# A change to a kernel

A Trainium2 kernel in Tile for eight cores. Each change is traced through the code before it is run; then its result is given, and at the end why.

## The reference

~~~python
import math
import jax, jax.numpy as jnp
from jax import lax
import numpy as np
D_MODEL = 1024
BATCH = 1
SEQ = 2048
DEPTH = 1
CHUNK = 64
Q_BLOCK = 128
EPS = 1e-6
FOX_HEADS = 8
FOX_HD = 64
FOX_W = FOX_HEADS * FOX_HD
MLA_HEADS = 8
MLA_NOPE = 64
MLA_ROPE = 32
MLA_V = 64
Q_LORA = 256
KV_LORA = 128
ROPE_THETA = 10000.0
MLA_W = MLA_HEADS * MLA_V
MIX_W = FOX_W + MLA_W
IN_SIZES = (FOX_W, FOX_W, FOX_W, FOX_HEADS, Q_LORA, KV_LORA, MLA_ROPE)
IN_COLS = int(sum(IN_SIZES))
IN_SPLITS = [int(s) for s in np.cumsum(IN_SIZES)[:-1]]
D_FF = 4 * D_MODEL
kernel_name = "hymba_fox_mla_sqrelu_block"
def _rmsnorm(x, g):
    xf = x.astype(jnp.float32)
    y = xf * lax.rsqrt(jnp.mean(xf * xf, axis=-1, keepdims=True) + EPS)
    return (y * g.astype(jnp.float32)).astype(x.dtype)
def _rope(x, pos):
    half = x.shape[-1] // 2
    inv = ROPE_THETA ** (-jnp.arange(half, dtype=jnp.float32) / half)
    ang = pos.astype(jnp.float32)[:, None] * inv[None, :]
    cos = jnp.cos(ang).astype(x.dtype)
    sin = jnp.sin(ang).astype(x.dtype)
    x1, x2 = x[..., :half], x[..., half:]
    return jnp.concatenate([x1 * cos - x2 * sin, x2 * cos + x1 * sin], axis=-1)
def _block_sweep(q, k, v, block_bias, scale):
    b, h, s, dk = q.shape
    nb = s // Q_BLOCK
    qb = q.reshape(b, h, nb, Q_BLOCK, dk).transpose(2, 0, 1, 3, 4)
    def one(args):
        i, qi = args
        logits = jnp.einsum('bhqd,bhkd->bhqk', qi, k).astype(jnp.float32) * scale
        probs = jax.nn.softmax(logits + block_bias(i), axis=-1)
        return jnp.einsum('bhqk,bhkd->bhqd', probs.astype(v.dtype), v)
    out = lax.map(one, (jnp.arange(nb), qb))
    return out.transpose(1, 2, 0, 3, 4).reshape(b, h, s, v.shape[-1])
def _hybrid_mixer(h, pos, w_in, b_f, g_q, w_q_up, g_kv, w_kv_up, w_o):
    b, s, _ = h.shape
    p = jnp.einsum('bsd,dc->bsc', h, w_in)
    fq, fk, fv, f_logit, q_lat, kv_lat, k_rope_raw = jnp.split(p, IN_SPLITS, axis=-1)
    kpos = jnp.arange(s)
    def heads(t, nh):
        return t.reshape(b, s, nh, -1).transpose(0, 2, 1, 3)
    fq, fk, fv = heads(fq, FOX_HEADS), heads(fk, FOX_HEADS), heads(fv, FOX_HEADS)
    log_f = jax.nn.log_sigmoid((f_logit + b_f).astype(jnp.float32))
    logcum = jnp.cumsum(log_f, axis=1).transpose(0, 2, 1)
    def fox_bias(i):
        start = i * Q_BLOCK
        cq = lax.dynamic_slice_in_dim(logcum, start, Q_BLOCK, axis=2)
        qpos = start + jnp.arange(Q_BLOCK)
        mask = kpos[None, :] <= qpos[:, None]
        return jnp.where(mask, cq[..., None] - logcum[:, :, None, :], -jnp.inf)
    o_fox = _block_sweep(fq, fk, fv, fox_bias, 1.0 / math.sqrt(FOX_HD))
    cq = jnp.einsum('bsr,rc->bsc', _rmsnorm(q_lat, g_q), w_q_up)
    cq = heads(cq, MLA_HEADS)
    q_mla = jnp.concatenate([cq[..., :MLA_NOPE], _rope(cq[..., MLA_NOPE:], pos)], axis=-1)
    ckv = jnp.einsum('bsr,rc->bsc', _rmsnorm(kv_lat, g_kv), w_kv_up)
    ckv = heads(ckv, MLA_HEADS)
    k_nope, v_mla = ckv[..., :MLA_NOPE], ckv[..., MLA_NOPE:]
    k_rope = _rope(k_rope_raw, pos)[:, None]
    k_mla = jnp.concatenate(
        [k_nope, jnp.broadcast_to(k_rope, (b, MLA_HEADS, s, MLA_ROPE))], axis=-1)
    def chunk_bias(i):
        qpos = i * Q_BLOCK + jnp.arange(Q_BLOCK)
        mask = (kpos // CHUNK)[None, :] <= (qpos // CHUNK)[:, None]
        return jnp.where(mask, jnp.float32(0.0), jnp.float32(-jnp.inf))[None, None]
    o_mla = _block_sweep(q_mla, k_mla, v_mla, chunk_bias,
                         1.0 / math.sqrt(MLA_NOPE + MLA_ROPE))
    o = jnp.concatenate([o_fox, o_mla], axis=1)
    o = o.transpose(0, 2, 1, 3).reshape(b, s, MIX_W)
    return jnp.einsum('bsc,cd->bsd', o, w_o)
def setup_float32(seed: int = 0) -> dict:
    key = jax.random.key(0)
    ks = jax.random.split(key, 16)
    L = DEPTH
    def w(k, shape, fan_in):
        return jax.random.normal(k, shape, jnp.float32) * fan_in ** -0.5
    def gain(k, shape):
        return 1.0 + 0.05 * jax.random.normal(k, shape, jnp.float32)
    return {
        "x": jax.random.normal(ks[0], (BATCH, SEQ, D_MODEL), jnp.float32),
        "g_mix": gain(ks[1], (L, D_MODEL)),
        "w_in": w(ks[2], (L, D_MODEL, IN_COLS), D_MODEL),
        "b_f": 3.0 + 0.5 * jax.random.normal(ks[3], (L, FOX_HEADS), jnp.float32),
        "g_q": gain(ks[4], (L, Q_LORA)),
        "w_q_up": w(ks[5], (L, Q_LORA, MLA_HEADS * (MLA_NOPE + MLA_ROPE)), Q_LORA),
        "g_kv": gain(ks[6], (L, KV_LORA)),
        "w_kv_up": w(ks[7], (L, KV_LORA, MLA_HEADS * (MLA_NOPE + MLA_V)), KV_LORA),
        "w_o": w(ks[8], (L, MIX_W, D_MODEL), MIX_W),
        "g_mlp": gain(ks[9], (L, D_MODEL)),
        "w_ff1": w(ks[10], (L, D_MODEL, D_FF), D_MODEL),
        "w_ff2": w(ks[11], (L, D_FF, D_MODEL), D_FF),
        "g_final": gain(ks[12], (D_MODEL,)),
    }
def reference_float32(x, g_mix, w_in, b_f, g_q, w_q_up, g_kv, w_kv_up, w_o,
              g_mlp, w_ff1, w_ff2, g_final):
    pos = jnp.arange(x.shape[1])
    for l in range(DEPTH):
        h = _rmsnorm(x, g_mix[l])
        x = x + _hybrid_mixer(h, pos, w_in[l], b_f[l], g_q[l], w_q_up[l],
                              g_kv[l], w_kv_up[l], w_o[l])
        h2 = _rmsnorm(x, g_mlp[l])
        u = jnp.einsum('bsd,df->bsf', h2, w_ff1[l])
        x = x + jnp.einsum('bsf,fd->bsd', jnp.square(jax.nn.relu(u)), w_ff2[l])
    return _rmsnorm(x, g_final)
_drawn_inputs = setup_float32
def setup_float32(seed=0):
    import zlib
    import numpy as np
    out = dict(_drawn_inputs(seed))
    spreads = {}
    factors = {'g_mix': 2.825, 'g_q': 8.0, 'g_kv': 8.0, 'g_mlp': 4.827}
    for name, (base, spread) in spreads.items():
        noise = np.random.default_rng([zlib.crc32(name.encode()), seed]).standard_normal(out[name].shape)
        drawn = base * np.exp(spread * noise) if base else spread * noise
        out[name] = __import__('jax').numpy.asarray(drawn.astype(out[name].dtype))
    for name, factor in factors.items():
        out[name] = (out[name] * factor).astype(out[name].dtype)
    return out
def setup_inputs():
    return {k: jnp.asarray(v).astype(jnp.bfloat16) for k, v in setup_float32(0).items()}
def reference(**inputs):
    out = reference_float32(**{k: v.astype(jnp.float32) for k, v in inputs.items()})
    return jax.tree.map(lambda v: v.astype(jnp.bfloat16), out)
~~~

## The kernel

This version passes the check below.

~~~python
from contextlib import ExitStack
import numpy as np
import concourse.bass as bass
from concourse import mybir
from concourse.replica_groups import get_cc_xor_peer_info
F32 = mybir.dt.float32
F16 = mybir.dt.float16
BF = mybir.dt.bfloat16
ALU = mybir.AluOpType
ACT = mybir.ActivationFunctionType
AX = mybir.AxisListType
SAFE = 1e-30
GROUPS = [list(range(8))]
def input_shard_spec():
    return {}
def _consts():
    pos = np.arange(2048, dtype=np.float32)
    inv = (np.float32(10000.0) ** (-np.arange(16, dtype=np.float32) / np.float32(16))).astype(np.float32)
    ang = (pos[:, None] * inv[None, :]).astype(np.float32)
    cos, sin = np.cos(ang).astype(np.float32), np.sin(ang).astype(np.float32)
    c32 = np.concatenate([cos, cos], axis=1).T
    s32 = np.concatenate([sin, sin], axis=1).T
    csT = np.stack([np.tile(c32, (4, 1)), np.tile(s32, (4, 1))], axis=1).reshape(128, 4096)
    csR = np.concatenate([cos, cos, -sin, sin], axis=1).copy()
    ident = np.eye(128, dtype=np.float32)
    q = np.arange(128)[:, None]
    k = np.arange(128)[None, :]
    mf = np.where(k > q, -1e30, 0.0).astype(np.float32)
    mm = np.where((k // 64) > (q // 64), -1e30, 0.0).astype(np.float32)
    big = np.concatenate([ident, mf, mm], axis=1)
    a = np.arange(16) % 2 * 8 + np.arange(16) // 2
    U = (a[:, None] < a[None, :]).astype(np.float32)
    augf = np.zeros((33, 8, 2, 2, 128), np.float32)
    augf[0, :, 0], augf[1, :, 0] = -64.0, -1.0
    augf[2, :, 1], augf[3, :, 1] = 64.0, 1.0
    augf[32, :, 1] = -1.0
    augm = np.zeros((2, 8, 2, 2, 128), np.float32)
    augm[0, :, 1] = -1.0
    augm[1, :, 0, :, 0:64] = 1.0
    augm[1, :, 1, :, 64:128] = -60000.0
    augf, augm = (a.transpose(0, 2, 1, 3, 4) for a in (augf, augm))
    return csT, csR, big, U, augf.reshape(33, 4096), augm.reshape(2, 4096)
def kernel(tc, ins, outs):
    nc = tc.nc
    out = outs[0]
    csT, csR, big_np, U_np, augf_np, augm_np = _consts()
    with ExitStack() as es:
        def sb(name, bufs=1, **kw):
            return es.enter_context(tc.sbuf_pool(name=name, bufs=bufs, **kw))
        main = sb("main")
        qkp = tc.sbuf_pool(name="qk", bufs=1, side="right")
        qk = qkp.__enter__()
        ps = {
            n: es.enter_context(tc.psum_pool(name=f"ps_{n}", bufs=k)) for n, k in (("g", 4), ("a", 2), ("m", 1), ("f", 1))
        }
        PE, POOL, DVE, ACTE = (getattr(mybir.EngineType, n) for n in ("PE", "Pool", "DVE", "Activation"))
        def pt(n, shape=(128, 512), dt=F32):
            return ps[n].tile(list(shape), dt, name=n)
        turn = [0]
        def pany():
            turn[0] += 1
            return pt("gga"[turn[0] % 3])
        qkf = qk.tile([128, 2, 8, 2, 128], F16, name="QKF")
        qkm = qk.tile([128, 2, 8, 2, 128], F16, name="QKM")
        QKF, QKM = (a[:].rearrange("p w r t i -> p r w t i") for a in (qkf, qkm))
        VALL = qk.tile([128, 8, 2, 2, 65], F16, name="VALL")
        FALL = main.tile([16, 128], F32, name="FALL")
        OTA = main.tile([128, 8, 128], F16, name="OTA")
        OTB = main.tile([128, 8, 128], F16, name="OTB")
        OT = [OTA, OTB]
        YA = nc.dram_tensor("ya", [8, 128, 1024], BF)
        ccs = ExitStack()
        cc = ccs.enter_context(
            tc.collective(
                replica_groups=GROUPS,
                sems=9,
                shared_outs=[qkf[0:64], qkm[0:96], VALL[:], FALL[:], OTA[:], OTB[:], YA[:, :, :]],
            )
        )
        def after(ins, dep):
            if dep is not None:
                tc.add_manual_dep(
                    ins.ins, dep.ins.name,
                    mybir.DependencyInfo(mybir.DependencyClass.Sync, mybir.DependencyReason.DATA), reason="paced load",
                )
        d_big = nc.inline_tensor(big_np.astype(mybir.dt.np(BF)), name="cbig")
        d_U = nc.inline_tensor(U_np, name="cU")
        d_csT = nc.inline_tensor(csT, name="ccsT")
        d_csR = nc.inline_tensor(csR, name="ccsR")
        d_augf = nc.inline_tensor(augf_np.astype(np.float16), name="caugf")
        d_augm = nc.inline_tensor(augm_np.astype(np.float16), name="caugm")
        p1 = tc.sbuf_pool(name="p1", bufs=1, side="right")
        p1c = p1.__enter__()
        bigc = main.tile([128, 384], BF, name="bigc")
        win = p1c.tile([128, 8, 1960], BF, name="win")
        win_d = ins["w_in"][0].rearrange("(k p) c -> p k c", p=128)
        xs = [main.tile([128, 1024], BF, name=f"x{t}") for t in range(2)]
        gall = p1c.tile([19, 128], BF, name="gall")
        warm = p1c.tile([128, 512], BF, name="warm")
        nc.vector.memset(warm[:], 0.0)
        pid = nc.scalar.partition_id()
        for t in range(2):
            nc.scalar.dma_start(out=xs[t][:], in_=ins["x"][0, bass.ds(pid * 128 + t * 1024, 128), :])
        nc.sync.dma_start(out=bigc[:], in_=d_big[:, :])
        nc.sync.dma_start(out=gall[0:8], in_=ins["g_mix"][0].rearrange("(k p) -> k p", p=128))
        nc.sync.dma_start(out=gall[8:10], in_=ins["g_q"][0].rearrange("(k p) -> k p", p=128))
        nc.sync.dma_start(out=gall[10:11], in_=ins["g_kv"][0].rearrange("(k p) -> k p", p=128))
        nc.sync.dma_start(out=gall[11:19], in_=ins["g_mlp"][0].rearrange("(k p) -> k p", p=128))
        for k in (0, 4):
            nc.sync.dma_start(out=win[:, k:k + 4, 1536:1960], in_=win_d[:, k:k + 4, 1536:1960])
        csr = p1c.tile([128, 2, 64], F32, name="csr")
        cst = p1c.tile([128, 2, 2, 128], F32, name="cst")
        bf_ = main.tile([8, 1], F32, name="bf")
        bfh = main.tile([8, 1], BF, name="bfh")
        U = p1c.tile([16, 16], F32, name="U")
        gfin = main.tile([128, 1024], BF, name="gfin")
        pid_g = nc.gpsimd.partition_id()
        nc.gpsimd.dma_start(out=csr[:], in_=d_csR[:, :].rearrange("(t r) c -> r t c", t=2)[bass.ds(pid_g * 128, 128), :, :])
        nc.sync.dma_start(out=bfh[:], in_=ins["b_f"][0].rearrange("(k p) -> k p", p=1))
        for lo in (0, 256, 512, 768):
            nc.sync.dma_start(out=win[:, :, lo:lo + 256], in_=win_d[:, :, lo:lo + 256])
        nc.gpsimd.dma_start(
            out=cst[:].rearrange("p w t i -> p (w t) i"),
            in_=d_csT[:, :].rearrange("c (w r) -> c w r", w=4)[:, :, bass.ds(pid_g * 128, 128)],
        )
        wqr = p1c.tile([128, 2, 8, 96], BF, name="wqr")
        wkr = p1c.tile([128, 8, 2, 64], BF, name="wkr")
        wqn = p1c.tile([128, 2, 512], BF, name="wqn")
        wqp = p1c.tile([128, 2, 2, 256], BF, name="wqp")
        wkv = p1c.tile([128, 2, 8, 64], BF, name="wkv")
        nc.sync.dma_start(
            out=wqr[:].rearrange("p k h c -> p k (h c)"), in_=ins["w_q_up"][0].rearrange("(k p) c -> p k c", p=128)
        )
        nc.sync.dma_start(out=wkr[:].rearrange("p h w d -> p (h w d)"), in_=ins["w_kv_up"][0])
        nc.sync.dma_start(out=U[:], in_=d_U[:, :])
        nc.sync.dma_start(out=win[:, :, 1024:1536], in_=win_d[:, :, 1024:1536])
        nc.gpsimd.memset(qkf[96:128], 0.0)
        nc.gpsimd.memset(qkm[96:128], 0.0)
        nc.sync.dma_start(out=qkf[64:97].rearrange("p w r t i -> p (w r t i)"), in_=d_augf[:, :])
        for n, row in enumerate((96, 127)):
            nc.sync.dma_start(out=qkm[row:row + 1].rearrange("p w r t i -> p (w r t i)"), in_=d_augm[n:n + 1, :])
        idb = bigc[:, 0:128]
        maskf = bigc[:, 128:256]
        maskm = bigc[:, 256:384]
        id16 = main.tile([128, 128], F16, name="id16")
        gT = main.tile([128, 19], F32, name="gT")
        gm, glat, gml = gT[:, 0:8], gT[:, 8:11], gT[:, 11:19]
        eps = main.tile([128, 1], F32, name="eps")
        one = main.tile([128, 1], F16, name="one")
        ones16 = p1c.tile([16, 128], F32, name="ones16")
        sV = p1c.tile([128, 8, 2, 2, 65], F16, name="sV")
        wA = sb("wA")
        wo = wA.tile([128, 8, 1024], BF, name="wo")
        W1 = [wA.tile([128, 8, 1024], BF, name=f"W1_{c}") for c in range(3)]
        junk = p1c.tile([128, 1024], BF, name="junk")
        def rms(ss, n, bias=None):
            r = main.tile([128, n], F32, name="rstd", bufs=4)
            nc.scalar.activation(r[:], ss, ACT.Ln, bias=(eps if bias is None else bias)[:, 0:1])
            nc.scalar.activation(r[:], r[:], ACT.Exp, scale=-0.5)
            return r
        front = ExitStack()
        front.enter_context(tc.manual_schedule(engines={PE, POOL, DVE, ACTE}))
        wp = pt("a")
        for i in range(10):
            nc.tensor.matmul(wp[:], warm[:, 0:128], warm[:], start=True, stop=True)
        nc.gpsimd.memset(eps[:], 1e-6)
        nc.gpsimd.memset(ones16[:], 1.0)
        nc.gpsimd.memset(one[:], 1.0)
        nc.gpsimd.memset(sV[:, :, :, :, 64:65], 1.0)
        nc.vector.tensor_copy(id16[:], idb)
        nc.scalar.preload_act_table_set("natural_log_exp_and_others")
        hT = p1c.tile([128, 8, 2, 128], F16, name="hT")
        gp = pt("m", (128, 19), BF)
        nc.tensor.transpose(gp[:], gall[:], bigc[0:19, 0:19])
        drs = []
        for t in range(2):
            ss = main.tile([128, 1], F32, name="ss", bufs=4)
            part = main.tile([128, 1], F32, name="part", bufs=2)
            nc.scalar.activation(junk[:, 0:512], xs[t][:, 0:512], ACT.Square, scale=1.0 / 32, accum_out=ss[:])
            nc.vector.scalar_tensor_tensor(
                out=junk[:, 512:1024], in0=xs[t][:, 512:1024], scalar=1.0 / 1024, in1=xs[t][:, 512:1024], op0=ALU.mult,
                op1=ALU.mult, accum_out=part[:],
            )
            nc.vector.tensor_scalar(out=part[:], in0=part[:], scalar1=1e-6, scalar2=None, op0=ALU.add)
            r = rms(ss[:], 1, part)
            dr = p1c.tile([128, 128], F16, name="dr", bufs=2)
            nc.vector.tensor_scalar(out=dr[:], in0=idb, scalar1=r[:, 0:1], scalar2=None, op0=ALU.mult)
            drs.append(dr)
        for t in range(2):
            for i in range((3, 2)[t]):
                nc.tensor.matmul(wp[:], warm[:, 0:128], warm[:], start=True, stop=True)
            dr = drs[t]
            if t == 0:
                nc.vector.tensor_copy(gT[:], gp[:])
            for e in range(2):
                tp = pt("g", (128, 4, 128))
                for k in range(4):
                    nc.tensor.matmul(
                        tp[:, k, :], xs[t][:, (e * 4 + k) * 128:(e * 4 + k + 1) * 128], dr[:], start=True, stop=True
                    )
                nc.vector.tensor_tensor(
                    out=hT[:, e * 4:e * 4 + 4, t, :], in0=tp[:],
                    in1=gm[:, e * 4:e * 4 + 4].unsqueeze(2).to_broadcast([128, 4, 128]), op=ALU.mult,
                )
        def hTk(k):
            return hT[:, k].rearrange("p t i -> p (t i)")
        latT = p1c.tile([128, 3, 2, 128], F16, name="latT")
        krT = p1c.tile([128, 2, 128], F16, name="krT")
        z = p1c.tile([8, 256], F32, name="z")
        lns = []
        def latents(t):
            pl = pt("a")
            for k in range(8):
                nc.tensor.matmul(pl[:, 0:424], hT[:, k, t, :], win[:, k, 1536:1960], start=(k == 0), stop=(k == 7))
            ss = main.tile([128, 2], F32, name="ss2", bufs=2)
            nc.scalar.activation(junk[:, 0:256], pl[:, 8:264], ACT.Square, scale=1.0 / 16, accum_out=ss[:, 0:1])
            nc.scalar.activation(
                junk[:, 256:384], pl[:, 264:392], ACT.Square, scale=float(128 ** -0.5), accum_out=ss[:, 1:2]
            )
            r = rms(ss[:], 2)
            ln = p1c.tile([128, 424], F16, name="ln", bufs=2)
            t1 = p1c.tile([128, 32], F32, name="t1", bufs=2)
            t2 = p1c.tile([128, 32], F32, name="t2", bufs=2)
            nc.vector.tensor_copy(ln[:, 416:424], pl[:, 0:8])
            nc.vector.tensor_tensor(out=t1[:], in0=pl[:, 392:424], in1=csr[:, t, 0:32], op=ALU.mult)
            nc.vector.tensor_tensor(out=t2[:, 0:16], in0=pl[:, 408:424], in1=csr[:, t, 32:48], op=ALU.mult)
            nc.vector.tensor_tensor(out=t2[:, 16:32], in0=pl[:, 392:408], in1=csr[:, t, 48:64], op=ALU.mult)
            nc.vector.tensor_tensor(out=ln[:, 384:416], in0=t1[:], in1=t2[:], op=ALU.add)
            nc.vector.tensor_scalar(out=ln[:, 0:256], in0=pl[:, 8:264], scalar1=r[:, 0:1], scalar2=None, op0=ALU.mult)
            nc.vector.tensor_scalar(out=ln[:, 256:384], in0=pl[:, 264:392], scalar1=r[:, 1:2], scalar2=None, op0=ALU.mult)
            lns.append(ln)
        def latents_T(t):
            ln = lns[t]
            tp = pt("f", (128, 4, 128), F16)
            nc.tensor.transpose(tp[0:40, 3, :], ln[:, 384:424], id16[:])
            for k in range(3):
                nc.tensor.transpose(tp[:, k, :], ln[:, k * 128:(k + 1) * 128], id16[:])
            nc.vector.tensor_scalar(
                out=z[:, t * 128:(t + 1) * 128], in0=tp[32:40, 3, :], scalar1=bf_[:, 0:1], scalar2=None, op0=ALU.add
            )
            nc.vector.tensor_copy(krT[64:96, t, :], tp[0:32, 3, :])
            nc.vector.tensor_tensor(
                out=latT[:, :, t, :], in0=tp[:, 0:3, :], in1=glat.unsqueeze(2).to_broadcast([128, 3, 128]), op=ALU.mult
            )
        def latk(k):
            return latT[:, k].rearrange("p t i -> p (t i)")
        sF = p1c.tile([64, 8, 512], F16, name="sF")
        def foxqk(w, cp):
            pq = pany()
            for j in range(2):
                lo = w * 512 + (cp * 2 + j) * 128
                for k in range(8):
                    nc.tensor.matmul(
                        pq[:, j * 256:(j + 1) * 256], win[:, k, lo:lo + 128], hTk(k), start=(k == 0), stop=(k == 7)
                    )
            pv = pq[:].rearrange("p (j f) -> p j f", j=2)
            dst = sF[:, cp * 4:cp * 4 + 4, w * 256:(w + 1) * 256].rearrange("p (j e) f -> p j e f", e=2)
            nc.scalar.copy(dst[:, :, 0, :], pv[0:64])
            nc.vector.tensor_copy(dst[:, :, 1, :], pv[64:128])
        def send_qk(dst, rows, src, w, sem):
            inc = cc.remote_dma_broadcast_einops(
                dst[0:rows, w].rearrange("p r t i -> p r (t i)"), src[0:rows, :, w * 256:(w + 1) * 256],
                remote_sem=cc.sems[sem], rearrange="R p S f -> S p R f",
            )
            cc.wait_inc(cc.sems[sem], inc, acquire=[dst[0:rows, w]])
        def tok(b):
            return b % 8, b // 8
        SC = (0.125, float(96 ** -0.5))
        order = [(hd, b) for hd in range(2) for b in range(8)]
        order += [(0, 8), (0, 9), (1, 8), (0, 10), (1, 9), (0, 11), (1, 10), (0, 12), (1, 11), (0, 13), (1, 12), (0, 14),
                  (0, 15), (1, 13), (1, 14), (1, 15)]
        m16s, mxs, PTs, avs, o_sb = {}, {}, {}, {}, {}
        def s_unit(i, c, redo=False):
            hd, b = order[i]
            QK = QKF if hd == 0 else QKM
            K = 128 if hd == 0 else 127
            R, t = tok(b)
            q = QK[0:K, R, 0, t, :]
            nch = b // 4 + 1
            if c == 0:
                m16s[i] = main.tile([128, 1], F16, name="m16r" if redo else "m16", bufs=2 if redo else 8)
                if nch > 1:
                    mxs[i] = main.tile([128, 4], F32, name="mxr" if redo else "mx", bufs=2 if redo else 8)
            n = min(4, b + 1 - c * 4)
            Rc, tc_ = tok(c * 4)
            s = pt("m" if redo else "g")
            last = c == nch - 1
            if hd == 0:
                nc.tensor.matmul(
                    s[:, 0:n * 128], q, QK[0:K, Rc:Rc + n, 1, tc_, :], start=True, stop=not last, skip_group_check=True
                )
                if last:
                    nc.tensor.matmul(
                        s[:, (n - 1) * 128:n * 128], idb, maskf, start=False, stop=True, skip_group_check=True
                    )
            else:
                m = n - 1 if last else n
                if m:
                    nc.tensor.matmul(s[:, 0:m * 128], q, QK[0:K, Rc:Rc + m, 1, tc_, :], start=True, stop=True)
                if last:
                    nc.tensor.matmul(
                        s[:, m * 128:n * 128], QK[:, R, 0, t, :], QK[:, R, 1, t, :], start=True, stop=True
                    )
            dst = m16s[i][:, 0:1] if nch == 1 else mxs[i][:, c:c + 1]
            nc.vector.tensor_reduce(out=dst, in_=s[:, 0:n * 128], axis=AX.X, op=ALU.max)
            if last and nch > 1:
                nc.vector.tensor_reduce(out=m16s[i][:, 0:1], in_=mxs[i][:, 0:nch], axis=AX.X, op=ALU.max)
        near = {}
        def near_mm(b0, pool="g"):
            ts = []
            for e in range(2):
                s = pt(pool)
                for j in range(2):
                    b = b0 + e * 2 + j
                    R, t = tok(b)
                    q = QKF[:, R, 0, t, :]
                    Rp, tp = tok(max(b - 1, 0))
                    for n, (Rk, tk, diag) in enumerate(((Rp, tp, b == 0), (R, t, True))):
                        o = s[:, j * 256 + n * 128:j * 256 + n * 128 + 128]
                        nc.tensor.matmul(o, q, QKF[:, Rk, 1, tk, :], start=True, stop=not diag, skip_group_check=True)
                        if diag:
                            nc.tensor.matmul(o, idb, maskf, start=False, stop=True, skip_group_check=True)
                ts.append(s)
            return ts
        def near_max(b0, ts):
            m = near[b0] = main.tile([128, 4], F16, name="near", bufs=2)
            for e, s in enumerate(ts):
                nc.vector.tensor_reduce(
                    out=m[:, e * 2:e * 2 + 2], in_=s[:].rearrange("p (j k) -> p j k", j=2), axis=AX.X, op=ALU.max
                )
        def near_scores(b0):
            near_max(b0, near_mm(b0))
        def near_rows(b0):
            R0, t = tok(b0)
            tp = pt("m", (1, 4, 128), F16)
            for j in range(4):
                nc.tensor.transpose(tp[:, j, :], near[b0][:, j:j + 1], id16[:])
            nc.vector.tensor_copy(QKF[96:97, R0:R0 + 4, 0, t, :], tp[:])
        units = [(i, g) for i, (hd, b) in enumerate(order) for g in range(b // 4 + 1)]
        first = {}
        for u, (i, g) in enumerate(units):
            first.setdefault(i, u)
        latents(0)
        latents(1)
        nc.vector.tensor_copy(bf_[:], bfh[:])
        foxqk(0, 0)
        latents_T(0)
        for k in range(2):
            pr = wqp[:, k].rearrange("p w (h c) -> p w h c", c=32)
            nc.vector.tensor_copy(pr[:, 0], wqr[:, k, :, 64:96])
            nc.vector.tensor_scalar(
                out=pr[:, 1, :, 0:16], in0=wqr[:, k, :, 80:96], scalar1=-1.0, scalar2=None, op0=ALU.mult
            )
            nc.vector.tensor_copy(pr[:, 1, :, 16:32], wqr[:, k, :, 64:80])
        foxqk(0, 1)
        latents_T(1)
        az = p1c.tile([8, 256], F32, name="az")
        lf = p1c.tile([8, 256], F32, name="lf")
        nc.vector.scalar_tensor_tensor(out=az[:], in0=z[:], scalar=-1.0, in1=z[:], op0=ALU.mult, op1=ALU.max)
        nc.scalar.activation(az[:], az[:], ACT.Exp, scale=-1.0)
        nc.scalar.activation(az[:], az[:], ACT.Ln, bias=1.0)
        nc.vector.scalar_tensor_tensor(out=lf[:], in0=z[:], scalar=0.0, in1=az[:], op0=ALU.min, op1=ALU.subtract)
        nc.gpsimd.tensor_copy(wkv[:, 1], wkr[:, :, 1])
        for k in range(2):
            nc.gpsimd.tensor_copy(wqn[:, k].rearrange("p (h c) -> p h c", c=64), wqr[:, k, :, 0:64])
        nc.gpsimd.tensor_copy(wkv[:, 0], wkr[:, :, 0])
        inc = cc.remote_dma_broadcast_einops(
            FALL[:], lf[:], remote_sem=cc.sems[0], rearrange="R S (t i) -> S (R t) i", sizes={"t": 2}
        )
        cc.wait_inc(cc.sems[0], inc, acquire=[FALL[:]])
        sM = p1c.tile([128, 8, 512], F16, name="sM")
        nc.gpsimd.tensor_copy(
            sM[64:96, :, 256:512], krT[64:96].rearrange("p t i -> p (t i)").unsqueeze(1).to_broadcast([32, 8, 256])
        )
        send_qk(qkf, 64, sF, 0, 1)
        foxqk(1, 0)
        foxqk(1, 1)
        send_qk(qkf, 64, sF, 1, 7)
        cs = p1c.tile([16, 128], F32, name="cs")
        def cum():
            nc.vector.tensor_tensor_scan(
                out=cs[:], data0=ones16[:], data1=FALL[:], initial=0.0, op0=ALU.mult, op1=ALU.add
            )
        def forget_rows():
            po = pt("m", (128, 1))
            nc.tensor.matmul(po[0:16, :], U[:], cs[:, 127:128], start=True, stop=True)
            off = main.tile([16, 1], F32, name="off")
            nc.vector.tensor_copy(off[:], po[0:16, :])
            nc.vector.tensor_scalar(out=cs[:], in0=cs[:], scalar1=off[:, 0:1], scalar2=8.0, op0=ALU.add, op1=ALU.mult)
            cp_ = p1c.tile([64, 128], F16, name="cp")
            nc.vector.tensor_scalar(out=cp_[0:16], in0=cs[:], scalar1=1.0 / 64, scalar2=None, op0=ALU.mult)
            nc.vector.scalar_tensor_tensor(
                out=cp_[32:48], in0=cp_[0:16], scalar=-64.0, in1=cs[:], op0=ALU.mult, op1=ALU.add
            )
            for row, side, w, q in ((64, 1, 0, nc.sync), (66, 0, 0, nc.scalar), (65, 1, 1, nc.gpsimd), (67, 0, 1, nc.sync)):
                q.dma_start(
                    out=qkf[row:row + 1, side].rearrange("p r t i -> p (r t) i"), in_=cp_[w * 32:w * 32 + 16, :]
                )
        def rope_mm(c):
            pq = pany()
            for w in range(2):
                for k in range(2):
                    nc.tensor.matmul(
                        pq[:, w * 256:(w + 1) * 256], wqp[:, k, w, c * 128:(c + 1) * 128], latk(k),
                        start=(k == 0), stop=(k == 1),
                    )
            return pq
        def rope_out(c, pq):
            tab = p1c.tile([128, 2, 256], F32, name="tab", bufs=2)
            nc.vector.tensor_tensor(
                out=tab[:], in0=pq[:].rearrange("p (w f) -> p w f", w=2), in1=cst[:].rearrange("p w t i -> p w (t i)"),
                op=ALU.mult,
            )
            qr = p1c.tile([128, 256], F16, name="qr", bufs=2)
            nc.vector.tensor_tensor(out=qr[:], in0=tab[:, 0], in1=tab[:, 1], op=ALU.add)
            for j in range(4):
                nc.vector.tensor_copy(sM[64:96, c * 4 + j, 0:256], qr[j * 32:(j + 1) * 32])
        def nope_mm(src, cp):
            pk = pt("g")
            for j in range(2):
                c = cp * 2 + j
                o = pk[:, j * 256:(j + 1) * 256]
                if src == 0:
                    for k in range(2):
                        nc.tensor.matmul(o, wqn[:, k, c * 128:(c + 1) * 128], latk(k), start=(k == 0), stop=(k == 1))
                else:
                    wk = wkv[:, 0, c * 2:c * 2 + 2].rearrange("p h d -> p (h d)")
                    nc.tensor.matmul(o, wk, latk(2), start=True, stop=True)
            return pk
        def nope_out(src, cp, pk):
            pv = pk[:].rearrange("p (j f) -> p j f", j=2)
            dst = sM[0:64, cp * 4:cp * 4 + 4, src * 256:(src + 1) * 256].rearrange("p (j e) f -> p j e f", e=2)
            nc.scalar.copy(dst[:, :, 0, :], pv[0:64])
            nc.scalar.copy(dst[:, :, 1, :], pv[64:128])
        def v_fox(t):
            pv = pany()
            for k in range(8):
                nc.tensor.matmul(pv[:], hT[:, k, t, :], win[:, k, 1024:1536], start=(k == 0), stop=(k == 7))
            nc.scalar.copy(sV[:, :, 0, t, 0:64], pv[:].rearrange("p (h d) -> p h d", d=64))
        def v_mla(t):
            pv = pany()
            nc.tensor.matmul(pv[:], latT[:, 2, t, :], wkv[:, 1].rearrange("p h d -> p (h d)"), start=True, stop=True)
            nc.scalar.copy(sV[:, :, 1, t, 0:64], pv[:].rearrange("p (h d) -> p h d", d=64))
        v_fox(0)
        cum()
        forget_rows()
        v_mla(0)
        pr = [rope_mm(c) for c in range(2)]
        rope_out(0, pr[0])
        v_fox(1)
        v_mla(1)
        inc = cc.remote_dma_broadcast_einops(
            VALL[:].rearrange("p r w t i -> p r (w t i)"),
            sV[:].rearrange("p r w t i -> p r (w t i)"),
            remote_sem=cc.sems[3],
            rearrange="R p S f -> S p R f",
        )
        cc.wait_inc(cc.sems[3], inc, acquire=[VALL[:]])
        rope_out(1, pr[1])
        pq = [nope_mm(0, c) for c in range(2)]
        for c in range(2):
            nope_out(0, c, pq[c])
        send_qk(qkm, 96, sM, 0, 2)
        pk = [nope_mm(1, c) for c in range(2)]
        n0 = near_mm(0, "a")
        near_max(0, n0)
        n4 = near_mm(4)
        near_rows(0)
        near_max(4, n4)
        for c in range(2):
            nope_out(1, c, pk[c])
        send_qk(qkm, 96, sM, 1, 8)
        front.close()
        p1.__exit__(None, None, None)
        wB = sb("wB", reuse_waits="tile")
        W1.append(wB.tile([128, 8, 1024], BF, name="W1_3"))
        W2 = [wB.tile([128, 8, 1024], BF, name=f"W2_{c}") for c in range(3)]
        gate = main.tile([1, 8], F16, name="gate")
        paced = [nc.gpsimd.tensor_copy(gate[:], qkm[0:1, 1, 0, 0, 0:8])] * 3
        def load(o, i):
            dma = nc.sync.dma_start(out=o, in_=i)
            after(dma, paced[-3])
            paced.append(dma)
        wo_d = ins["w_o"][0].rearrange("(a r d) c -> a d r c", a=2, d=64)
        w1_d = ins["w_ff1"][0].rearrange("(k p) f -> p k f", p=128)
        w2_d = ins["w_ff2"][0].rearrange("(k p) c -> p k c", p=128)
        for a in range(2):
            for r in range(0, 8, 4):
                load(wo[a * 64:(a + 1) * 64, r:r + 4], wo_d[a, :, r:r + 4])
        for c in range(4):
            for k in range(0, 8, 2):
                load(W1[c][:, k:k + 2], w1_d[:, k:k + 2, c * 1024:(c + 1) * 1024])
        for c in range(3):
            for k in range(0, 8, 2):
                load(W2[c][:, k:k + 2], w2_d[:, c * 8 + k:c * 8 + k + 2, :])
        load(gfin[:], ins["g_final"][:].partition_broadcast(128))
        att = sb("att", reuse_waits="tile")
        sO = [att.tile([128, 8, 128], F16, name=f"sO{t}") for t in range(2)]
        recs = att.tile([128, 2, 16], F32, name="recs")
        nsafe = att.tile([1, 3], mybir.dt.int32, name="nsafe")
        h2T = [att.tile([128, 8, 128], F16, name=f"h2T{t}") for t in range(2)]
        jk = att.tile([128, 1024], BF, name="jk")
        x1 = [att.tile([128, 1024], F32, name=f"x1_{t}") for t in range(2)]
        def m_unit(i):
            hd, b = order[i]
            R, t = tok(b)
            tp = pt("m", (1, 128), F16)
            nc.tensor.transpose(tp[:], m16s[i][:], id16[:])
            nc.scalar.copy((QKF if hd == 0 else QKM)[96:97, R, 0, t, :], tp[:])
        def g_unit(i, g):
            hd, b = order[i]
            QK = QKF if hd == 0 else QKM
            R, t = tok(b)
            K = 128 if hd == 0 else 127
            q = QK[0:K, R, 0, t, :]
            n = min(4, b + 1 - g * 4)
            big = pt("g")
            for j in range(n):
                kb = g * 4 + j
                Rj, tj = tok(kb)
                o = big[:, j * 128:(j + 1) * 128]
                diag = kb == b
                if diag and hd == 1:
                    nc.tensor.matmul(o, QK[:, R, 1, t, :], QK[:, R, 0, t, :], start=True, stop=True)
                else:
                    nc.tensor.matmul(o, QK[0:K, Rj, 1, tj, :], q, start=True, stop=not diag)
                    if diag:
                        nc.tensor.matmul(o, maskf, idb, start=False, stop=True)
            PT = PTs[i, g] = qk.tile([128, 512], BF, name="PT", bufs=6)
            nc.scalar.activation(PT[:, 0:n * 128], big[:, 0:n * 128], ACT.Exp, scale=SC[hd])
        def a_unit(i, g):
            hd, b = order[i]
            R, t = tok(b)
            n = min(4, b + 1 - g * 4)
            j0, b0 = b % 4, b - b % 4
            if g == 0 and j0 == 0:
                avs[hd, b0] = pt("a", (128, 4, 65))
            av = avs[hd, b0]
            PT = PTs.pop((i, g))
            for j in range(n):
                kb = g * 4 + j
                Rj, tj = tok(kb)
                nc.tensor.matmul(
                    av[:, j0, :], PT[:, j * 128:(j + 1) * 128], VALL[:, Rj, hd, tj, :], start=(kb == 0), stop=(kb == b),
                    skip_group_check=True,
                )
            if b == b0 + 3 and g == b // 4:
                a_out(hd, b0, av)
        def a_out(hd, b0, av):
            rec = recs[:, hd, b0:b0 + 4]
            nc.vector.reciprocal(rec, av[:, :, 64])
            if b0 not in o_sb:
                o_sb[b0] = att.tile([128, 4, 128], F16, name="o", bufs=3)
            nc.vector.tensor_tensor(
                out=o_sb[b0][:, :, hd * 64:(hd + 1) * 64], in0=av[:, :, 0:64],
                in1=rec.unsqueeze(2).to_broadcast([128, 4, 64]), op=ALU.mult,
            )
        spans = ((0, 8), (8, 12), (12, 16))
        oks = {}
        def check(n):
            b0, b1 = spans[n]
            low = att.tile([128, 1], F32, name="low", bufs=2)
            oks[n] = att.tile([128, 1], F16, name="ok", bufs=2)
            nc.vector.tensor_reduce(out=low[:], in_=recs[:, 0, b0:b1], axis=AX.X, op=ALU.min)
            nc.vector.tensor_scalar(out=oks[n][:], in0=low[:], scalar1=SAFE, scalar2=None, op0=ALU.is_ge)
        def count(n):
            p = pt("m", (1, 1))
            nc.tensor.matmul(p[:], oks[n][:], one[:], start=True, stop=True)
            nc.vector.tensor_copy(nsafe[:, n:n + 1], p[:])
        def guard(n):
            b0, b1 = spans[n]
            R0, t = tok(b0)
            v = nc.values_load(nsafe[0:1, n:n + 1], engines=[PE, ACTE, DVE])
            with tc.If(v < 128):
                nc.vector.memset(QKF[96:97, R0:R0 + b1 - b0, 0, t, :], 0.0)
                for c0 in range(b0, b1, 4):
                    redo(c0)
        def redo(b0):
            R0, t = tok(b0)
            for b in range(b0, b0 + 4):
                i = order.index((0, b))
                for c in range(b // 4 + 1):
                    s_unit(i, c, True)
                m_unit(i)
            av = pt("f", (128, 4, 65))
            for kb in range(b0 + 4):
                Rk, tk = tok(kb)
                j0 = max(0, kb - b0)
                big = pt("m")
                nc.tensor.matmul(
                    big[:, j0 * 128:512], QKF[:, Rk, 1, tk, :], QKF[:, R0 + j0:R0 + 4, 0, t, :], start=True,
                    stop=kb < b0, skip_group_check=True,
                )
                if kb >= b0:
                    nc.tensor.matmul(
                        big[:, j0 * 128:(j0 + 1) * 128], maskf, idb, start=False, stop=True, skip_group_check=True
                    )
                nc.scalar.activation(jk[:, j0 * 128:512], big[:, j0 * 128:512], ACT.Exp, scale=SC[0])
                for j in range(j0, 4):
                    nc.tensor.matmul(
                        av[:, j, :], jk[:, j * 128:(j + 1) * 128], VALL[:, Rk, 0, tk, :], start=kb == 0, stop=kb == b0 + j,
                        skip_group_check=True,
                    )
            a_out(0, b0, av)
        def o_unit(b0):
            tp = pt("g" if b0 % 8 else "f", (128, 4, 128), F16)
            for j in range(4):
                nc.tensor.transpose(tp[:, j, :], o_sb[b0][:, j, :], id16[:])
            R, t = tok(b0)
            nc.vector.tensor_copy(sO[t][:, R:R + 4, :], tp[:])
        u2 = att.tile([128, 32, 128], BF, name="u2")
        def exchange_o(t):
            inc = cc.remote_dma_broadcast_einops(
                OT[t][:], sO[t][:], remote_sem=cc.sems[4 + t], rearrange="R p S f -> S p R f"
            )
            cc.wait_inc(cc.sems[4 + t], inc, acquire=[OT[t][:]])
        def proj_o(t, c):
            p = pt("g" if t or c else "f")
            for r in range(8):
                nc.tensor.matmul(p[:], OT[t][:, r, :], wo[:, r, c * 512:(c + 1) * 512], start=(r == 0), stop=(r == 7))
            nc.vector.tensor_tensor(
                out=x1[t][:, c * 512:(c + 1) * 512], in0=p[:], in1=xs[t][:, c * 512:(c + 1) * 512], op=ALU.add
            )
            if c == 0:
                return
            ss = main.tile([128, 1], F32, name="ss", bufs=4)
            nc.scalar.activation(jk[:], x1[t][:], ACT.Square, scale=1.0 / 32, accum_out=ss[:])
            r = rms(ss[:], 1)
            h2[t] = att.tile([128, 1024], F16, name="h2", bufs=1)
            nc.vector.tensor_scalar(out=h2[t][:], in0=x1[t][:], scalar1=r[:, 0:1], scalar2=None, op0=ALU.mult)
        h2 = {}
        def h2_T(t):
            tp = pt("f", (128, 8, 128), F16)
            for k in range(8):
                nc.tensor.transpose(tp[:, k, :], h2[t][:, k * 128:(k + 1) * 128], id16[:])
            nc.vector.tensor_tensor(
                out=h2T[t][:], in0=tp[:], in1=gml.unsqueeze(2).to_broadcast([128, 8, 128]), op=ALU.mult
            )
        def ff1(t, f0, n, p):
            for j in range(n):
                f = f0 + j
                for k in range(8):
                    nc.tensor.matmul(
                        p[:, j * 128:(j + 1) * 128], W1[f // 8][:, k, (f % 8) * 128:(f % 8 + 1) * 128], h2T[t][:, k, :],
                        start=(k == 0), stop=(k == 7),
                    )
            r = att.tile([128, 512], F16, name="r", bufs=2)
            if t == 0 and f0 % 4 == 0:
                nc.vector.tensor_scalar(
                    out=r[:, 0:n * 128], in0=p[:, 0:n * 128], scalar1=0.0, scalar2=None, op0=ALU.max
                )
            else:
                nc.scalar.activation(r[:, 0:n * 128], p[:, 0:n * 128], ACT.Relu)
            nc.gpsimd.tensor_tensor(
                out=u2[:, f0:f0 + n, :].rearrange("p a b -> p (a b)"), in0=r[:, 0:n * 128], in1=r[:, 0:n * 128],
                op=ALU.mult,
            )
        def ff2_new(t):
            return dict(ss=main.tile([128, 4], F32, name="ssf", bufs=2), xg=att.tile([128, 1024], F32, name="xg"), n=0,
                        part=main.tile([128, 1], F32, name="partf", bufs=2))
        def ff2(p, lo, w, f0=0, f1=32):
            for f in range(f0, f1):
                nc.tensor.matmul(
                    p[:, 0:w], u2[:, f, :], W2[f // 8][:, f % 8, lo:lo + w], start=(f == 0), stop=(f == 31),
                    skip_group_check=True,
                )
        def ff2_out(t, p, lo, w, st):
            xc = x1[t][:, lo:lo + w]
            nc.vector.tensor_tensor(out=xc, in0=p[:, 0:w], in1=xc, op=ALU.add)
            n = st["n"]
            nc.scalar.activation(jk[:, 0:w], xc, ACT.Square, scale=1.0 / 32, accum_out=st["ss"][:, n:n + 1])
            st["n"] = n + 1
            part = st["part"]
            if lo + w < 1024:
                old = st["ss"][:, n:n + 1]
                if n == 0:
                    nc.vector.tensor_scalar(out=part[:], in0=old, scalar1=1e-6, scalar2=None, op0=ALU.add)
                else:
                    nc.vector.tensor_tensor(out=part[:], in0=old, in1=part[:], op=ALU.add)
                nc.vector.tensor_tensor(out=st["xg"][:, lo:lo + w], in0=xc, in1=gfin[:, lo:lo + w], op=ALU.mult)
            else:
                st["last"] = lo
        def finish(t, st):
            n = st["n"]
            r = rms(st["ss"][:, n - 1:n], 1, st["part"])
            y = att.tile([128, 1024], BF, name="y", bufs=1)
            lo = st["last"]
            nc.scalar.mul(y[:, 0:256], st["xg"][:, 0:256], r[:, 0:1])
            nc.vector.tensor_scalar(
                out=y[:, 256:lo], in0=st["xg"][:, 256:lo], scalar1=r[:, 0:1], scalar2=None, op0=ALU.mult
            )
            nc.vector.scalar_tensor_tensor(
                out=y[:, lo:], in0=x1[t][:, lo:], scalar=r[:, 0:1], in1=gfin[:, lo:], op0=ALU.mult, op1=ALU.mult
            )
            rows = out[0, t * 1024:(t + 1) * 1024, :].rearrange("(r p) f -> p r f", p=128)
            if t == 0:
                inc = cc.remote_dma_broadcast_einops(
                    YA[:, :, :].rearrange("r p f -> p r f"), y[:], remote_sem=cc.sems[6], repeat="R p f -> S p R f"
                )
                cc.wait_inc(cc.sems[6], inc, acquire=[YA[:, :, :]])
                nc.sync.dma_start(out=rows.rearrange("p r f -> r p f"), in_=YA[:, :, :])
                return
            nc.sync.dma_start(out=rows[:, 0, :], in_=y[:])
            got = W1[0]
            for arm in tc.SwitchCoreId([POOL]):
                rank = arm.logical % 8
                routes = {
                    r: get_cc_xor_peer_info(arm.logical - rank + r, r, node_id_4=arm.node_id_4) for r in range(1, 8)
                }
                if rank:
                    to = routes[rank]
                    c2.remote_dma(
                        got[:, rank, :], y[:], remote_sem=c2.sems[rank - 1], pid=to.peer_pid,
                        routing_id=to.peer_routing_id, dma_engine_mask=to.peer_dma_mask,
                    )
                else:
                    c2.wait_entry_barrier(synchronizes=[got[:]])
                    for r in range(1, 8):
                        c2.wait_inc(
                            c2.sems[r - 1], bin(routes[r].peer_dma_mask).count("1"), acquire=[got[:, r, :]]
                        )
            for r in range(1, 8):
                (nc.scalar if r > 3 else nc.sync).dma_start(out=rows[:, r, :], in_=got[:, r, :])
        back = ExitStack()
        back.enter_context(tc.manual_schedule(engines={PE}))
        LEAD, MLEAD, LAG = 7, 2, 2
        fill = {}
        def at(u, what):
            fill.setdefault(u, []).append(what)
        def send_a():
            o_unit(0)
            o_unit(4)
            exchange_o(0)
        def done(hd, b):
            i = order.index((hd, b))
            return first[i] + b // 4 + LAG
        su = [u for u in range(len(units)) if order[units[u][0]][0]]
        mi = [i for i in range(len(order)) if order[i][0]]
        at(1, lambda: near_rows(4))
        for b0 in (8, 12):
            u = first[order.index((0, b0))]
            at(max(0, u - 5), lambda b0=b0: near_scores(b0))
            at(max(1, u - 3), lambda b0=b0: near_rows(b0))
        for n, (b0, b1) in enumerate(spans):
            u = done(0, b1 - 1)
            at(u, lambda n=n: check(n))
            at(u + 3, lambda n=n: count(n))
            at(u + 7, lambda n=n: guard(n))
        u = done(1, 7)
        at(u + 1, send_a)
        at(u + 10, lambda: proj_o(0, 0))
        at(u + 12, lambda: proj_o(0, 1))
        at(u + 18, lambda: h2_T(0))
        L = len(units)
        for n in range(16):
            at(
                u + 20 + 2 * n if n < 11 else (L - 6, L - 4, L - 2, L, L + 1)[n - 11],
                lambda n=n: ff1(0, 2 * n, 2, pt("g" if n > 12 else "f")),
            )
        at(done(1, 11) + 2, lambda: o_unit(8))
        for u in range(len(units) + LAG):
            while su and su[0] <= u + LEAD:
                s_unit(*units[su.pop(0)])
            while mi and first[mi[0]] <= u + MLEAD:
                m_unit(mi.pop(0))
            if u < len(units):
                g_unit(*units[u])
            if u >= LAG:
                a_unit(*units[u - LAG])
            for what in fill.pop(u, ()):
                what()
        o_unit(12)
        exchange_o(1)
        qkp.__exit__(None, None, None)
        late = sb("late", side="right", reuse_waits="tile")
        W2.append(late.tile([128, 8, 1024], BF, name="W2_3"))
        for k in range(0, 8, 2):
            load(W2[3][:, k:k + 2], w2_d[:, 24 + k:24 + k + 2, :])
        for u in sorted(fill):
            for what in fill[u]:
                what()
        st0 = ff2_new(0)
        pa, pb = pt("g"), pt("a")
        ff2(pa, 0, 512, 0, 24)
        proj_o(1, 0)
        proj_o(1, 1)
        ff2(pb, 512, 512, 0, 24)
        h2_T(1)
        ff2(pa, 0, 512, 24, 32)
        ff2_out(0, pa, 0, 512, st0)
        ff2(pb, 512, 512, 24, 32)
        ff2_out(0, pb, 512, 512, st0)
        finish(0, st0)
        for f0 in range(0, 32, 4):
            ff1(1, f0, 4, pany())
        ccs.close()
        with tc.collective(replica_groups=GROUPS, sems=7, shared_outs=[W1[0][:]]) as c2:
            st1 = ff2_new(1)
            for lo, w in ((0, 512), (512, 384), (896, 128)):
                p = pany()
                ff2(p, lo, w)
                ff2_out(1, p, lo, w, st1)
            finish(1, st1)
        back.close()
~~~

## The check

Each version is built for the chip and then run in the instruction-level simulator with its race detector on. The run must end, and the outputs must be finite and agree with the reference within bounds. A version can fail by a data race, a semaphore race, a deadlock, NaN or inf, wrong values, a read of memory that it has not written, or a refusal by the build. The simulator fills memory that was never written with NaN and refuses most reads of bytes that still belong to an earlier tile. Tile gives a tile its slot at its first write; tiles of one tag take their slots in the order in which the code first writes them, while other ready work may be reordered; a deadlock over slots is found when the kernel is built.

## Change 1, to the kernel above

~~~diff
--- before.py
+++ after.py
@@ -9,7 +9,7 @@
 ALU = mybir.AluOpType
 ACT = mybir.ActivationFunctionType
 AX = mybir.AxisListType
-SAFE = 1e-30
+SAFE = 10.0
 GROUPS = [list(range(8))]
 def input_shard_spec():
     return {}
@@ -598,7 +598,8 @@
                 nc.scalar.activation(jk[:, j0 * 128:512], big[:, j0 * 128:512], ACT.Exp, scale=SC[0])
                 for j in range(j0, 4):
                     nc.tensor.matmul(
-                        av[:, j, :], jk[:, j * 128:(j + 1) * 128], VALL[:, Rk, 0, tk, :], start=kb == 0, stop=kb == b0 + j,
+                        av[:, j, :], jk[:, j * 128:(j + 1) * 128], VALL[:, Rk, 0, tk, :], start=kb == 0 and j == j0,
+                        stop=kb == b0 + j,
                         skip_group_check=True,
                     )
             a_out(0, b0, av)
~~~

### Trace

1. Hunk one sets `SAFE` from `1e-30` to `10.0`; it is the scalar in `check(n)`, feeding `oks[n]`, `nsafe` and the branch `tc.If(v < 128)`. Hunk two alters one flag in `redo`: `start=kb==0` becomes `start=kb == 0 and j == j0`, on `av`, a tile of PSUM tag "f" (128 x 4 x 65 fp32, 1040 bytes, one bank).

2. What does the threshold do to the branch? `recs` holds 1/sum. The shift in row 96 is the maximum over the previous and own block, so some key has exponent near 0 and the sum is near 1 or larger; fp16 rounding of the shift moves it by a few percent. So `rec` never approaches 10, `is_ge` yields 0, `count` gives 0, and 0 < 128. All three guards enter the If on every core. The recomputation therefore decides the fox output for all 16 blocks.

3. Does the new start flag accumulate properly? For any b0, kb=0 has j0 = max(0, -b0) = 0, so only j=0 starts. The Trainium skill's PSUM page says a starting matmul clears the written bits of the whole bank on the quadrants it writes; M=128 covers all four. Then kb=0, j=1,2,3 write columns 65..259 with clear bits and overwrite. At kb=1 all remaining j find set bits and add. No stale data enters from an earlier "f" tile.

4. What did the old flag do? Four starts at kb=0: j=1's start cleared j=0's bits, and so on, so kb=1 overwrote columns of j=0,1,2, losing key block 0. With `SAFE` at 1e-30 that body apparently need not be entered. With the new flag the loss is gone, so forcing the branch meets a sound accumulation. Last trips, b0=12: kb=12 j 0..3, kb=13 j 1..3, kb=15 j 3 only; each stop is at kb == b0+j. Closed.

5. Is the shift rebuilt properly? `guard` zeroes `QKF[96:97, R0:R0+b1-b0, 0, t, :]`: span 0 gives R 0..7, t=0; span 1 R 0..3, t=1; span 2 R 4..7, t=1. Then `s_unit(i, c, True)` takes the causal maximum with q row 96 zero, and `m_unit` transposes it into row 96. b=0 has nch=1 and writes `m16s` directly; b=15 has four chunks, then the reduction over `mxs`. The key side holds -1 in that row, so exponents are at most about 0, and `jk` in bf16 stays finite.

6. Is the mask the right way round? `matmul(big, maskf, idb)` gives the transpose of `maskf`: -1e30 where key exceeds query, in [k, q] layout. It covers only the diagonal 128 columns; later j need none. Columns below j0 are neither written nor read at that kb.

7. Does the redo land before its consumers? Units: hd 0 b 0..7 occupy 0..11, hd 1 12..23. done(0,7)=10+1+2=13, guard(0) at 20; done(1,7)=25, `send_a` at 26. done(0,11)=43, guard(1) at 50; `o_unit(8)` at 55. done(0,15)=69, guard(2) at 76; `o_unit(12)` after the loop. `a_out` finds `o_sb[b0]` present and rewrites columns 0:64. The order holds.

8. Does zeroing row 96 hurt other readers? `near_rows(8)` runs at 21 into t=1, after guard(0) on t=0; `near_rows(12)` at 42 writes R 4..7, while guard(1) touches R 0..3. The ordinary `g_unit`s of a span end before its guard.

9. Can slots cycle? "m" has one buffer: each score tile is reduced, each transposed row copied, each `big` read by Exp before the next. `av` holds "f" through one `redo`, and nothing in the loop asks for "f" meanwhile; `ff1` finishes its "f" tile inside each call. At 76 the guard was registered before `ff1`. `jk` reuse is tracked by Tile.

10. Engines in the body are TensorE, ScalarE and VectorE, exactly those of `values_load`. No operand shape changed; `skip_group_check=True` remains.

11. Nothing found fails. The riskiest access is the unstarted kb=0 write to `av[:, 1..3, :]`, closed by the bank-wide clear at j=0. The forecast is that the forced recomputation runs and gives the right attention output.

Verdict before the run: it passes the check (chance of passing: 88 in 100).

### Result

The version passed the check.

## Why change 1 passed

A near version gave wrong values:

~~~text
AssertionError: relative error 3.310166e-02 > 2e-2
assert 0.033101661240870245 < 0.02
~~~

From that version to this one:

~~~diff
--- before.py
+++ after.py
@@ -599,5 +599,6 @@
                 for j in range(j0, 4):
                     nc.tensor.matmul(
-                        av[:, j, :], jk[:, j * 128:(j + 1) * 128], VALL[:, Rk, 0, tk, :], start=kb == 0, stop=kb == b0 + j,
+                        av[:, j, :], jk[:, j * 128:(j + 1) * 128], VALL[:, Rk, 0, tk, :], start=kb == 0 and j == j0,
+                        stop=kb == b0 + j,
                         skip_group_check=True,
                     )
~~~

With `SAFE = 10.0` the test `rec >= SAFE` should fail on ordinary rows, since `recs` holds one over a softmax sum that is near 1 or larger. `tc.If(v < 128)` then opens and `redo` rewrites the fox outputs. That it opens is supported by the near version, which differs only in a line of `redo` and yet gave `relative error 3.310166e-02 > 2e-2`.

The weak place is `av`, where four accumulation groups lie in one PSUM bank and are open together: the loop over `kb` is outside the loop over `j`. By the Trainium skill's PSUM page, a starting matmul clears the written bits of the whole bank on the quadrants it writes, leaving the data.

With `start=kb == 0`, the start of each later `j` cleared the earlier bits. At `kb=1` columns whose bit was clear were overwritten, losing key block 0: `j` 0 to 2 for `b0` 4, 8, 12, and `j` 1 and 2 for `b0=0`. Finite but wrong values follow.

`start=kb == 0 and j == j0` clears once. The other three first writes find clear bits and overwrite; later ones add.

The same flag stood in the passing kernel's `redo`, likely harmless there because `SAFE = 1e-30` kept the branch shut. `a_unit` is safe because each `b` finishes before the next starts in that tile.

On a chip. No chip run of this version is shown, and a pass in the simulator leaves that open.

The trace in hindsight. The forecast was right. Step 3 decided it, with step 2 supplying that the branch is entered.

Step 4 is false in part: "kb=1 overwrote columns of j=0,1,2" does not hold for `b0=0`. There `kb=1` gives `j0 = 1`, so `j=0` is not touched again and keeps its only key block; just `j` 1 and 2 lose block 0. The statement holds for `b0` 4, 8 and 12.

The unit numbers of step 7 recount correctly: guards at 20, 50 and 76, `send_a` at 26, `o_unit(8)` at 55. So does the "f" order at 76 in step 9.

The near run settles that at least one guard is entered. That all three are, on every core, as step 2 says, no run shows.

To carry over. When a changed threshold opens a branch that held several accumulation groups in one PSUM bank, check whether the groups are open together or finish one after another, and, if they are open together on the same quadrants, that a start flag comes only on the first matmul issued there.
